# A change to a kernel

A Trainium2 kernel in Tile for eight cores. Each change is traced through the code before it is run; then its result is given, and at the end why.

## The inputs

From the reference program:

~~~python
D_MODEL = 1024
BATCH = 1
SEQ = 256
DEPTH = 1
SSM_EXPAND = 2
D_INNER = SSM_EXPAND * D_MODEL
SSM_HEAD_DIM = 64
SSM_HEADS = D_INNER // SSM_HEAD_DIM
SSM_GROUPS = 4
SSM_STATE = 128
SSM_CONV = 4
SSM_CHUNK = 128
D_CONV = D_INNER + 2 * SSM_GROUPS * SSM_STATE
ATT_HEADS = 16
ATT_HEAD_DIM = 64
ATT_KV_GROUPS = 4
ATT_HPG = ATT_HEADS // ATT_KV_GROUPS
ATT_WIDTH = ATT_HEADS * ATT_HEAD_DIM
KV_WIDTH = ATT_KV_GROUPS * ATT_HEAD_DIM
CMP_BLOCK = 32
CMP_STRIDE = 16
CMP_HIDDEN = 256
SLC_BLOCK = 64
SLC_TOPK = 16
WINDOW = 512
ATT_Q_BLOCK = 64
FORCE_BONUS = 1000.0
N_BRANCH = 2
EPS = 1e-6
NEG_INF = -1e30
IN_SIZES = (D_INNER, D_CONV, SSM_HEADS, ATT_WIDTH, 6 * KV_WIDTH, 3 * ATT_HEADS, ATT_WIDTH, N_BRANCH * D_MODEL)
IN_SPLITS = tuple(int(v) for v in np.cumsum(IN_SIZES)[:-1])
IN_TOTAL = int(sum(IN_SIZES))
kernel_name = 'hybrid_ssd_nsa_griffin_block'
_drawn_inputs = setup_float32
def setup_float32(seed: int = 0) -> dict:
    key = jax.random.key(0)
    ks = jax.random.split(key, 24)
    nl = DEPTH
    def nrm(k, shape, sd):
        return jax.random.normal(k, shape, jnp.float32) * sd
    dt0 = jnp.exp(jax.random.uniform(ks[9], (nl, SSM_HEADS), jnp.float32, math.log(1e-3), math.log(1e-1)))
    fan_cmp = CMP_BLOCK * ATT_HEAD_DIM
    return {
        'x': nrm(ks[0], (BATCH, SEQ, D_MODEL), 1.0),
        'c': nrm(ks[1], (BATCH, D_MODEL), 1.0),
        'w_ada': nrm(ks[2], (nl, D_MODEL, 3 * D_MODEL), 0.5 * D_MODEL ** -0.5),
        'b_ada': nrm(ks[3], (nl, 3 * D_MODEL), 0.01),
        'g_pre': 1.0 + nrm(ks[4], (nl, D_MODEL), 0.05),
        'g_post': 1.0 + nrm(ks[5], (nl, D_MODEL), 0.05),
        'w_in': nrm(ks[6], (nl, D_MODEL, IN_TOTAL), D_MODEL ** -0.5),
        'conv_w': nrm(ks[7], (nl, SSM_CONV, D_CONV), SSM_CONV ** -0.5),
        'conv_b': nrm(ks[8], (nl, D_CONV), 0.01),
        'dt_bias': dt0 + jnp.log(-jnp.expm1(-dt0)),
        'a_log': jnp.log(jax.random.uniform(ks[10], (nl, SSM_HEADS), jnp.float32, 1.0, 16.0)),
        'd_skip': 1.0 + nrm(ks[11], (nl, SSM_HEADS), 0.1),
        'g_ssm_norm': 1.0 + nrm(ks[12], (nl, D_INNER), 0.05),
        'w_ssm_out': nrm(ks[13], (nl, D_INNER, D_MODEL), D_INNER ** -0.5),
        'cmp_pos_k': nrm(ks[14], (nl, CMP_BLOCK, ATT_HEAD_DIM), 0.1),
        'cmp_w1_k': nrm(ks[15], (nl, fan_cmp, CMP_HIDDEN), fan_cmp ** -0.5),
        'cmp_w2_k': nrm(ks[16], (nl, CMP_HIDDEN, ATT_HEAD_DIM), CMP_HIDDEN ** -0.5),
        'cmp_pos_v': nrm(ks[17], (nl, CMP_BLOCK, ATT_HEAD_DIM), 0.1),
        'cmp_w1_v': nrm(ks[18], (nl, fan_cmp, CMP_HIDDEN), fan_cmp ** -0.5),
        'cmp_w2_v': nrm(ks[19], (nl, CMP_HIDDEN, ATT_HEAD_DIM), CMP_HIDDEN ** -0.5),
        'w_nsa_out': nrm(ks[20], (nl, ATT_WIDTH, D_MODEL), ATT_WIDTH ** -0.5),
        'w_out': nrm(ks[21], (nl, D_MODEL, D_MODEL), D_MODEL ** -0.5),
    }
def setup_float32(seed=0):
    import zlib
    import numpy as np
    out = dict(_drawn_inputs(seed))
    spreads = {}
    factors = {'b_ada': 4.38,
     'conv_b': 8.0,
     'd_skip': 2.923,
     'g_ssm_norm': 2.891,
     'cmp_pos_k': 64.0,
     'cmp_pos_v': 6.157,
     'cmp_w1_k': 5.192,
     'cmp_w2_k': 5.071}
    for name, (base, spread) in spreads.items():
        noise = np.random.default_rng([zlib.crc32(name.encode()), seed]).standard_normal(out[name].shape)
        drawn = base * np.exp(spread * noise) if base else spread * noise
        out[name] = jnp.asarray(drawn.astype(out[name].dtype))
    for name, factor in factors.items():
        out[name] = (out[name] * factor).astype(out[name].dtype)
    return out
def setup_inputs():
    return {k: jnp.asarray(v).astype(jnp.bfloat16) for k, v in setup_float32(0).items()}
~~~

## The kernel

This version passes the check below. Parts that the changes do not touch are left out, as marked.

~~~python
from contextlib import ExitStack
import ml_dtypes
import numpy as np
import concourse.bass as bass
from concourse import mybir
BF = mybir.dt.bfloat16
F32 = mybir.dt.float32
ACT = mybir.ActivationFunctionType
ALU = mybir.AluOpType
AX = mybir.AxisListType
ALL = ("core_a", "core_b", "hbm")
GROUPS = [list(range(8))]
EPS = 1e-6
def input_shard_spec():
    return {
        "w_ada": (None, None, ALL),
        "b_ada": (None, ALL),
        "dt_bias": (None, ALL),
        "a_log": (None, ALL),
        "d_skip": (None, ALL),
        "g_ssm_norm": (None, ALL),
        "w_ssm_out": (None, ALL, None),
# ... lines 23 to 28 left out
def _bf(a):
    return np.ascontiguousarray(np.asarray(a, np.float32).astype(ml_dtypes.bfloat16))
def _consts():
    i = np.arange(128)
    k, l = i[:, None], i[None, :]
    ident = (k == l).astype(np.float32)
# ... lines 35 to 64 left out
    kaug[:, :512] = np.tile(np.arange(256), 2)
# ... lines 66 to 72 left out
def kernel(tc, ins, outs):
    nc = tc.nc
    V, S, G, P, SY = nc.vector, nc.scalar, nc.gpsimd, nc.tensor, nc.sync
# ... lines 76 to 82 left out
    ET = mybir.EngineType
    order = {ET.PE, ET.Activation, ET.DVE, ET.SP, ET.Pool}
    with ExitStack() as st:
# ... lines 86 to 91 left out
        def T(shape, dt, name):
            return sb.tile(shape, dt, name=name)
        def pp():
            return psp.tile([128, 256], F32, name="pp", tag="pp")
        def big(shape, dt):
            return psb.tile(shape, dt, name="big", tag="big")
        def mm(shape, dt):
            return psm.tile(shape, dt, name="mm", tag="mm")
        ada = T([128, 8, 3], F32, "ada")
        kva = T([64, 8, 272], BF, "kva")
        hg = T([128, 8, 60], BF, "hg")
# ... lines 103 to 111 left out
        sem_of = {t.name: cc.sems[i] for i, t in enumerate(shared)}
        def exchange(out, in_, pattern="R p f -> S p R f", kind="repeat", view=None):
            sem = sem_of[out.name]
            dst = out[:] if view is None else view
            inc = cc.remote_dma_broadcast_einops(dst, in_, remote_sem=sem, **{kind: pattern})
            cc.wait_inc(sem, inc, acquire=[dst])
# ... lines 118 to 121 left out
        pid = SY.partition_id()
        pidg = G.partition_id()
        pidv = V.partition_id()
# ... lines 125 to 134 left out
        ident = T([128, 128], BF, "ident")
        vc8 = T([8, 128], BF, "vc8")
        S.dma_start(out=vc8[:], in_=ins["c"][0].rearrange("(k p) -> k p", p=128))
        S.dma_start(out=ident[:], in_=ident_d[:, :])
        bada = T([1, 384], BF, "bada")
        S.dma_start(out=bada[:], in_=ins["b_ada"][:, :])
        vt_in = T([34, 128], BF, "vt_in")
        S.dma_start(out=vt_in[0:8, :], in_=ins["g_pre"][0].rearrange("(k p) -> k p", p=128))
# ... lines 143 to 151 left out
        G.dma_start(out=vt_in[8:16, :], in_=ins["g_post"][0].rearrange("(k p) -> k p", p=128))
        G.dma_start(out=vt_in[32:34, :], in_=ins["g_ssm_norm"][0].rearrange("(k p) -> k p", p=128))
        pos_in = T([4, 128], BF, "pos_in")
        G.dma_start(out=pos_in[:, 0:64], in_=ins["cmp_pos_k"][0])
        G.dma_start(out=pos_in[:, 64:128], in_=ins["cmp_pos_v"][0])
        win = ins["w_in"][0].rearrange("(k p) n -> p k n", p=128)
# ... lines 158 to 162 left out
        def load(out, in_, ahead=6):
            d = SY.dma_start(out=out, in_=in_)
            if out.free_size() * out.partition_size() < 60000:
                return
            if len(flight) >= ahead:
                tc.add_manual_dep(d.ins, flight[-ahead].ins.name, sync_dep, reason="bounded queue")
            flight.append(d)
        def load_halves(out, in_, ahead=6):
            n = out.shape[1] // 2
            for q in range(2):
                load(out[:, n * q : n * q + n], in_[:, n * q : n * q + n], ahead)
        w_kvc = T([128, 8, 64], BF, "w_kvc")
        kv_off = 6176 + (pid % 2) * 256 + g * 64
        load(w_kvc[:], win[:, :, bass.ds(kv_off, 64)])
        w_t = T([128, 8, 10], BF, "w_t")
        load(w_t[:, :, 0:4], win[:, :, bass.ds(pid * 4 + 5120, 4)])
        dtb = T([128, 4], BF, "dtb")
        load(dtb[:], ins["dt_bias"][0:1, :].broadcast_to([128, 4]))
        alog = T([128, 4], BF, "alog")
        load(alog[:], ins["a_log"][0:1, :].broadcast_to([128, 4]))
        w_kk = T([128, 8, 2, 64], BF, "w_kk")
        w_q = T([128, 8, 128], BF, "w_q")
        load_halves(w_q, win[:, :, bass.ds(pid * 128 + 5152, 128)])
        qaT = T([66, 2, 256], BF, "qaT")
        kaT = T([66, 528], BF, "kaT")
        load(qaT[64:66], qaug_d[bass.ds(pid, 1), :, :, :])
        load(kaT[64:66, :], kaug_d[:, :])
        for b in range(2):
            load(w_kk[:, :, b, :], kvv[:, :, 1 + b, 0, bass.ds(g, 1), :])
        ct = T([128, 930], BF, "ct")
        load(ct[:], ct_d[:, :])
        cb = T([1, 512], BF, "cb")
        load(cb[:, 0:256], ins["conv_b"][:, bass.ds(pid * 256, 256)])
        load(
            cb[:, 256:512].rearrange("o (a n) -> o a n", a=2),
            ins["conv_b"][:, 2048:3072].rearrange("o (a g n) -> o a g n", a=2, g=4)[:, :, bass.ds(g, 1), :],
        )
        w_bc = [T([128, 8, 128], BF, f"w_bc{a}") for a in range(2)]
        for a in range(2):
            for q in range(2):
                load(w_bc[a][:, 4 * q : 4 * q + 4], bcv[:, 4 * q : 4 * q + 4, a, bass.ds(g, 1), :])
        w1 = {}
        w2 = {}
        for n in "kv":
            w1[n] = T([128, 2, 256], BF, "w1" + n)
            load(w1[n][:], ins["cmp_w1_" + n][0].rearrange("(i p) h -> p i h", p=128))
            w2[n] = T([128, 2, 64], BF, "w2" + n)
            load(w2[n][:], ins["cmp_w2_" + n][0].rearrange("(a p) d -> p a d", p=128))
        w_xs = T([128, 8, 256], BF, "w_xs")
        for q in range(2):
            load(w_xs[:, 4 * q : 4 * q + 4], win[:, 4 * q : 4 * q + 4, bass.ds(pid * 256 + 2048, 256)])
        w_vv = T([128, 8, 2, 64], BF, "w_vv")
        w_z = T([128, 8, 256], BF, "w_z")
        load_halves(w_z, win[:, :, bass.ds(pid * 256, 256)])
        for b in range(2):
            load(w_vv[:, :, b, :], kvv[:, :, 1 + b, 1, bass.ds(g, 1), :])
        load(w_t[:, :, 4:10], win[:, :, bass.ds(pid * 6 + 7712, 6)])
        w_za = T([128, 8, 128], BF, "w_za")
        load_halves(w_za, win[:, :, bass.ds(pid * 128 + 7760, 128)])
        w_so = T([128, 2, 1024], BF, "w_so")
        load_halves(w_so, ins["w_ssm_out"][0].rearrange("(j p) n -> p j n", p=128))
        w_mg = [T([128, 8, 128], BF, f"w_mg{a}") for a in range(2)]
        for a in range(2):
            load_halves(w_mg[a], mgv[:, :, a, bass.ds(pid, 1), :])
        w_no = T([128, 8, 128], BF, "w_no")
        load_halves(w_no, ins["w_nsa_out"][0].rearrange("(k p) n -> p k n", p=128))
        et = T([8, 2, 128], BF, "et")
        load(et[:], e_d[:, :, :])
        bst = T([128, 128], F32, "bst")
        load(bst[:], bs_d[:, :])
        xq = T([128, 256], BF, "xq")
        for j in range(4):
            load(
                xq[32 * j : 32 * j + 32, :],
                ins["x"][0][bass.ds(pid * 32, 32), 256 * j : 256 * j + 256],
            )
        T0, SL, NEGM, MCB = ct[:, 0:256], ct[:, 256:384], ct[:, 384:512], ct[:, 512:896]
        ones = ct[:, 128:256]
        qa = [qaT[:, h, :] for h in range(2)]
        ka = [kaT[:, 256 * b : 256 * b + 256] for b in range(2)]
        kca = kaT[:, 512:528]
        wps = psa.tile([128, 256], F32, name="acc", tag="acc")
        def warm(n):
            for _ in range(n):
                P.matmul(wps[:], dum[:, 0:128], dum[:], start=True, stop=True)
        warm(15)
        identf = T([128, 128], F32, "identf")
        G.tensor_copy(identf[:], ident[:])
        onerow = T([1, 256], BF, "onerow")
        V.memset(onerow[:], 1.0)
# ... lines 253 to 259 left out
        junk2 = T([128, 1024], BF, "junk2")
        V.tensor_tensor_reduce(junk2[:], x[:, 0, :], x[:, 0, :], 1.0, 0.0, ALU.mult, ALU.add, accum_out=ssx[:, 0:1])
        S.activation(junk[:], x[:, 1, :], ACT.Square, accum_out=ssx[:, 1:2])
        cps = mm([128, 8], BF)
        P.transpose(cps[:], vc8[:], ident[0:8, 0:8])
        cT = T([128, 8], BF, "cT")
        V.tensor_copy(cT[:], cps[:])
        msx = T([128, 2], F32, "msx")
        V.tensor_scalar(msx[:], ssx[:], 1.0 / 1024, EPS, ALU.mult, ALU.add)
        rsx = T([128, 2], F32, "rsx")
        G.tensor_tensor(rsx[:], msx[:], mhalf[:, 0:2], ALU.pow)
# ... lines 271 to 288 left out
        vt = T([128, 34], F32, "vt")
        V.tensor_copy(vt[:], vps[:])
        diag = T([128, 16, 128], BF, "diag")
        def dg(ti, t):
            return (t * 2 + ti) if ti < 2 else (8 + t * 2 + ti - 2)
        def mkdiag(ti):
            for t in range(4):
                i = dg(ti, t)
                (G if ti < 2 else V).tensor_scalar(diag[:, i, :], ident[:], vt[:, 16 + i : 17 + i], None, ALU.mult)
        for ti in (2, 3, 0, 1):
            mkdiag(ti)
        dsk = T([128, 2], BF, "dsk")
# ... lines 301 to 313 left out
        adaf = ada[:].rearrange("p r f -> p (r f)")
# ... lines 315 to 317 left out
        for k in range(8):
# ... lines 319 to 321 left out
            else:
                S.activation(hT[:, k, :], src, ACT.Identity, bias=adaf[:, k : k + 1], scale=s1[:, k : k + 1])
        def projT(w, ps=None):
            ps = pp() if ps is None else ps
            for k in range(8):
                P.matmul(ps[:], w(k), hT[:, k, :], start=(k == 0), stop=(k == 7))
            return ps
        def small(lo, hi):
            tps = mm([128, 2, 6], F32)
            for c in range(2):
                for k in range(8):
                    P.matmul(tps[:, c, 0 : hi - lo], hT[:, k, 128 * c : 128 * c + 128], w_t[:, k, lo:hi], start=(k == 0), stop=(k == 7))
            return tps[:, :, 0 : hi - lo]
        def conv_in(w, ti, dve=False):
            ps = projT(w)
            if dve:
                V.tensor_copy(uc[ti][:, 3:259], ps[:])
            else:
                S.activation(uc[ti][:, 3:259], ps[:], ACT.Copy)
        def conv(ti):
            ps2 = mm([128, 256], F32)
            for t in range(4):
                P.matmul(ps2[:], diag[:, dg(ti, t), :], uc[ti][:, t : t + 256], start=(t == 0), stop=False)
            P.matmul(ps2[:], cb[:, 128 * ti : 128 * ti + 128], onerow[:], start=False, stop=True)
            th = wk.tile([128, 256], F32, name="th", tag="th")
            S.activation(th[:], ps2[:], ACT.Tanh, scale=0.5)
            o = T([128, 256], BF, f"cv{ti}")
            V.scalar_tensor_tensor(o[:], th[:], 1.0, ps2[:], ALU.add, ALU.mult)
            return o
        def silu2(ps, name):
            th = wk.tile([128, 256], F32, name="th", tag="th")
            S.activation(th[:], ps[:], ACT.Tanh, scale=0.5)
            zs = T([128, 256], BF, name)
            V.scalar_tensor_tensor(zs[:], th[:], 1.0, ps[:], ALU.add, ALU.mult)
            return zs
        pps = mm([64, 8], BF)
        for ni in range(2):
            P.transpose(pps[:, 4 * ni : 4 * ni + 4], pos_in[:, 64 * ni : 64 * ni + 64], ident[0:4, 0:4])
        posT = T([64, 8], F32, "posT")
        kvps = pp()
        for k in range(8):
            P.matmul(kvps[0:64, :], w_kvc[:, k, :], hT[:, k, :], start=(k == 0), stop=(k == 7))
        kvraw = T([64, 256], BF, "kvraw")
        S.activation(kvraw[:], kvps[0:64, :], ACT.Copy)
        exchange(kva, kvraw[:], view=kva[:, :, 0:256])
        dps = small(0, 4)
        dtr = T([128, 2, 4], F32, "dtr")
        V.tensor_tensor(dtr[:], dps, dtb[:].unsqueeze(1).broadcast_to([128, 2, 4]), ALU.add)
        dt = T([128, 2, 4], F32, "dt")
        S.activation(dt[:], dtr[:], ACT.Softplus)
        aexp = T([128, 4], F32, "aexp")
        S.activation(aexp[:], alog[:], ACT.Exp)
        qps = projT(lambda k: w_q[:, k, :])
        V.tensor_scalar(qa[0][0:64, :], qps[0:64, :], 0.125, None, ALU.mult)
        V.tensor_scalar(qa[1][0:64, :], qps[64:128, :], 0.125, None, ALU.mult)
        V.tensor_copy(posT[:], pps[:])
        dth = T([128, 2, 4], F32, "dth")
        V.tensor_scalar(dth[:], dt[:], 0.5, None, ALU.mult)
        adt = T([128, 2, 4], F32, "adt")
        V.scalar_tensor_tensor(adt[:], dt[:], -1.0, aexp[:].unsqueeze(1).broadcast_to([128, 2, 4]), ALU.mult, ALU.mult)
        slm = T([128, 2, 4, 128], BF, "slm")
        tr1 = T([128, 4, 128], BF, "tr1")
        def seg_in(c, hs):
            for h in hs:
                (G if c else V).tensor_scalar(slm[:, c, h, :], SL, adt[:, c, h : h + 1], None, ALU.mult)
                if c == 0:
                    S.activation(tr1[:, h, :], T0[:, 0:128], ACT.Copy, scale=adt[:, 1, h : h + 1])
        dec0 = T([128, 4, 256], BF, "dec0")
        dec1 = T([128, 4, 128], BF, "dec1")
        def seg0(hp):
            sg = big([128, 2, 256], F32)
            for q in range(2):
                h = 2 * hp + q
                P.matmul(sg[:, q, :], slm[:, 0, h, :], T0, start=True, stop=False)
                P.matmul(sg[:, q, 128:256], ones, tr1[:, h, :], start=False, stop=True)
            S.activation(dec0[:, 2 * hp : 2 * hp + 2, :], sg[:], ACT.Exp)
        dskh = T([128, 2], F32, "dskh")
        G.tensor_scalar(dskh[:], dsk[:], 0.5, None, ALU.mult)
        ddiag = T([128, 2, 128], BF, "ddiag")
        for j in range(2):
            G.tensor_scalar(ddiag[:, j, :], ident[:], dskh[:, j : j + 1], None, ALU.mult)
        seg_in(1, range(4))
        kps = projT(lambda k: w_kk[:, k].rearrange("p a d -> p (a d)"))
        S.activation(ka[0][0:64, :], kps[0:64, :], ACT.Copy)
        S.activation(ka[1][0:64, :], kps[64:128, :], ACT.Copy)
        Pm = T([128, 2, 2, 2, 256], BF, "Pm")
        Pc = T([128, 2, 2, 16], BF, "Pc")
        rs = T([128, 2, 2, 3], F32, "rs")
        nmx = T([128, 2, 2, 2], F32, "nmx")
        nmc = T([128, 2, 2], F32, "nmc")
        cf = T([128, 2, 2, 3], F32, "cf")
        def score(h, c):
            n = 128 * (c + 1)
            sp = big([128, 2, 256], F32)
            for b in range(2):
                P.matmul(sp[:, b, 0:n], qa[h][:, 128 * c : 128 * c + 128], ka[b][:, 0:n], start=True, stop=False)
                P.matmul(sp[:, b, n - 128 : n], ident[:], NEGM, start=False, stop=True)
            V.tensor_reduce(nmx[:, c, h, :], sp[:, :, 0:n], AX.X, ALU.max, negate=True)
            for b in range(2):
                S.activation(Pm[:, c, h, b, 0:n], sp[:, b, 0:n], ACT.Exp, bias=nmx[:, c, h, b : b + 1], accum_out=rs[:, c, h, 1 + b : 2 + b])
        def cf_scale(h):
            V.reciprocal(cf[:, :, h, 1:3], rs[:, :, h, 1:3])
            V.scalar_tensor_tensor(cf[:, :, h, 1:3], gsig[:, :, h, 1:3], 1.0, cf[:, :, h, 1:3], ALU.add, ALU.mult)
            for c in range(2):
                for b in range(2):
                    n = 128 * (c + 1)
                    V.tensor_scalar(Pm[:, c, h, b, 0:n], Pm[:, c, h, b, 0:n], cf[:, c, h, 1 + b : 2 + b], None, ALU.mult)
        M0 = T([128, 4, 256], BF, "M0")
        M1 = T([128, 4, 128], BF, "M1")
        def mask0(j):
            V.tensor_tensor(M0[:, 2 * j : 2 * j + 2], dec0[:, 2 * j : 2 * j + 2], cbm[:, 0:256].unsqueeze(1).broadcast_to([128, 2, 256]), ALU.mult)
        def mask1(eng, j):
            eng.tensor_tensor(M1[:, 2 * j : 2 * j + 2], dec1[:, 2 * j : 2 * j + 2], cbm[:, 256:384].unsqueeze(1).broadcast_to([128, 2, 128]), ALU.mult)
        conv_in(lambda k: w_bc[0][:, k, :], 2, dve=True)
        score(0, 0)
        conv_in(lambda k: w_bc[1][:, k, :], 3, dve=True)
        bT = conv(2)
        score(0, 1)
        KK = {n: T([128, 2, 4, 15], BF, "KK" + n) for n in "kv"}
        for ni, n in enumerate("kv"):
            src = kva[:, ni:8:2, bass.ds(pidv * 4, 240)].rearrange("p g (j u) -> p u g j", u=16)
            for q in range(2):
                pos = posT[:, 4 * ni + q : 4 * ni + q + 3 : 2].unsqueeze(2).unsqueeze(3).broadcast_to([64, 2, 4, 15])
                V.tensor_tensor(KK[n][64 * q : 64 * q + 64], src[:, q : q + 3 : 2], pos, ALU.add)
        cT2 = conv(3)
        hps = mm([128, 4, 4, 15], F32)
        for ni, n in enumerate("kv"):
            for a in range(2):
                for i in range(2):
                    P.matmul(hps[:, :, 2 * a + ni, :], w1[n][:, i, 128 * a : 128 * a + 128], KK[n][:, i], start=(i == 0), stop=(i == 1))
        hsb = T([128, 4, 2, 60], BF, "hsb")
        S.activation(hsb[:], hps[:].rearrange("p g a j -> p g (a j)").unsqueeze(2).broadcast_to([128, 4, 2, 60]), ACT.Copy)
        exchange(hg, hsb[:].rearrange("p g q f -> p (g q) f"), "R p S f -> S p R f", "rearrange")
        seg_in(0, (0, 1))
        conv_in(lambda k: w_xs[:, k, 0:128], 0)
        score(1, 0)
        conv_in(lambda k: w_xs[:, k, 128:256], 1)
        xs0 = conv(0)
        seg_in(0, (2, 3))
        score(1, 1)
        cbps = mm([128, 384], F32)
        P.matmul(cbps[:, 0:256], bT[:, 0:128], cT2[:], start=True, stop=True)
        P.matmul(cbps[:, 256:384], bT[:, 128:256], cT2[:, 128:256], start=True, stop=True)
        cbm = T([128, 384], BF, "cbm")
        V.tensor_tensor(cbm[:], cbps[:], MCB, ALU.mult)
        seg0(0)
        xs1 = conv(1)
        xsT = [xs0, xs1]
        seg0(1)
        sg = big([128, 4, 128], F32)
        for h in range(4):
            P.matmul(sg[:, h, :], slm[:, 1, h, :], T0[:, 0:128], start=True, stop=True)
        S.activation(dec1[:], sg[:], ACT.Exp)
        mask0(0)
        mask1(G, 1)
        gps = small(4, 10)
        gsig = T([128, 2, 2, 3], F32, "gsig")
        S.activation(gsig[:].rearrange("p c h b -> p c (h b)"), gps, ACT.Tanh, scale=0.5)
        vtps = projT(lambda k: w_vv[:, k].rearrange("p a d -> p (a d)"))
        vT = T([128, 256], BF, "vT")
        S.activation(vT[:], vtps[:], ACT.Copy)
        xtp = big([128, 2, 256], BF)
        for j in range(2):
            for c in range(2):
                P.transpose(xtp[:, c, 128 * j : 128 * j + 128], xsT[j][:, 128 * c : 128 * c + 128], ident[:])
        mask1(V, 0)
        mask0(1)
        xdt = T([128, 2, 4, 64], BF, "xdt")
        for c in range(2):
            V.tensor_tensor(
                xdt[:, c], xtp[:, c, :].rearrange("p (h d) -> p h d", h=4),
                dth[:, c, :].unsqueeze(2).broadcast_to([128, 4, 64]), ALU.mult,
            )
        z0ps = projT(lambda k: w_z[:, k, 0:128])
        cf_scale(0)
        hsum = mm([128, 60], F32)
        for r in range(8):
            P.matmul(hsum[:], ident[:], hg[:, r, :], start=(r == 0), stop=(r == 7))
        hth = T([128, 60], F32, "hth")
        S.activation(hth[:], hsum[:], ACT.Tanh, scale=0.5)
        zs0 = silu2(z0ps, "zs0")
        hid = T([128, 2, 2, 15], BF, "hid")
        V.scalar_tensor_tensor(hid[:].rearrange("p a n j -> p (a n j)"), hth[:], 1.0, hsum[:], ALU.add, ALU.mult)
        z1ps = projT(lambda k: w_z[:, k, 128:256])
        cvps = mm([64, 80], F32)
        for a in range(2):
            P.matmul(cvps[:, 0:15], w2["k"][:, a, :], hid[:, a, 0, :], start=(a == 0), stop=(a == 1))
        for a in range(2):
            P.matmul(cvps[0:15, 16:80], hid[:, a, 1, :], w2["v"][:, a, :], start=(a == 0), stop=(a == 1))
        V.tensor_scalar(kca[0:64, 0:15], cvps[:, 0:15], 0.5, None, ALU.mult)
        vcs = T([15, 64], BF, "vcs")
        V.tensor_scalar(vcs[:], cvps[0:15, 16:80], 0.5, None, ALU.mult)
        cf_scale(1)
        zs1 = silu2(z1ps, "zs1")
        zsl = [zs0, zs1]
        gsh = T([128, 2], F32, "gsh")
        G.tensor_scalar(gsh[:], vt[:, 32:34], 0.5, None, ALU.mult)
        y2 = T([128, 2, 256], BF, "y2")
        yn = T([128, 2, 256], BF, "yn")
        sq = T([128, 2, 256], BF, "sq")
        def ssd(j):
            yp = psa.tile([128, 256], F32, name="acc", tag="acc")
            for q in range(2):
                h = 2 * j + q
                o = yp[64 * q : 64 * q + 64, :]
                P.matmul(o, ddiag[:, j, 64 * q : 64 * q + 64], xsT[j][:], start=True, stop=False)
                P.matmul(o, xdt[:, 0, h, :], M0[:, h, :], start=False, stop=False)
                P.matmul(o[:, 128:256], xdt[:, 1, h, :], M1[:, h, :], start=False, stop=True)
            V.tensor_tensor(y2[:, j, :], yp[:], zsl[j][:], ALU.mult)
            S.activation(sq[:, j, :], y2[:, j, :], ACT.Square)
        pts = []
        def ptrans(h):
            ptp = big([128, 2, 384], BF)
            for b in range(2):
                P.transpose(ptp[:, b, 0:128], Pm[:, 0, h, b, 0:128], ident[:])
                P.transpose(ptp[:, b, 128:256], Pm[:, 1, h, b, 0:128], ident[:])
                P.transpose(ptp[:, b, 256:384], Pm[:, 1, h, b, 128:256], ident[:])
            pt = wk.tile([128, 2, 384], BF, name="pt", tag="pt")
            S.activation(pt[:], ptp[:], ACT.Copy) if h == 0 else V.tensor_copy(pt[:], ptp[:])
            pts.append(pt)
        ssd(0)
        ptrans(0)
        ssd(1)
        for j in range(2):
            V.tensor_scalar(yn[:, j, :], y2[:, j, :], gsh[:, j : j + 1], None, ALU.mult)
        scp = mm([128, 2, 2, 16], F32)
        for c in range(2):
            for h in range(2):
                P.matmul(scp[:, c, h, 0:15], qa[h][:, 128 * c : 128 * c + 128], kca[:, 0:15], start=True, stop=False)
                P.matmul(scp[:, c, h, 0:15], ident[:], ct[:, 896 + 16 * c : 896 + 16 * c + 15], start=False, stop=True)
        V.tensor_reduce(nmc[:], scp[:, :, :, 0:15], AX.X, ALU.max, negate=True)
        for c in range(2):
            for h in range(2):
                S.activation(Pc[:, c, h, 0:15], scp[:, c, h, 0:15], ACT.Exp, bias=nmc[:, c, h : h + 1], accum_out=rs[:, c, h, 0:1])
        vps2 = mm([128, 2, 128], BF)
        for c in range(2):
            P.transpose(vps2[:, c, :], vT[:, 128 * c : 128 * c + 128], ident[:])
        vv = T([128, 2, 128], BF, "vv")
        S.activation(vv[:], vps2[:], ACT.Copy)
        V.reciprocal(cf[:, :, :, 0], rs[:, :, :, 0])
        V.scalar_tensor_tensor(cf[:, :, :, 0], gsig[:, :, :, 0], 1.0, cf[:, :, :, 0], ALU.add, ALU.mult)
        V.tensor_tensor(cf[:, :, :, 0], cf[:, :, :, 0], ct[:, 928:930].unsqueeze(2).broadcast_to([128, 2, 2]), ALU.mult)
        V.tensor_tensor(Pc[:, :, :, 0:15], Pc[:, :, :, 0:15], cf[:, :, :, 0:1].broadcast_to([128, 2, 2, 15]), ALU.mult)
        zaps = projT(lambda k: w_za[:, k, :])
        ptrans(1)
        zas = silu2(zaps, "zas")
        pctp = mm([15, 2, 256], BF)
        for c in range(2):
            for h in range(2):
                P.transpose(pctp[:, h, 128 * c : 128 * c + 128], Pc[:, c, h, 0:15], ident[:])
        pct = T([15, 2, 256], BF, "pct")
        S.activation(pct[:], pctp[:], ACT.Copy)
        ssp = mm([128, 2], F32)
        for c in range(2):
            for j in range(2):
                P.matmul(ssp[:, c : c + 1], sq[:, j, 128 * c : 128 * c + 128], ones[:, 0:1], start=(j == 0), stop=(j == 1))
        ssr = T([128, 2], F32, "ssr")
        ssr_i = S.activation(ssr[:], ssp[:], ACT.Copy)
        exchange(ssg, ssr[:])
        op = psa.tile([128, 256], F32, name="acc", tag="acc")
        for h in range(2):
            pt = pts[h]
            o = op[64 * h : 64 * h + 64, :]
            P.matmul(o, vcs[:], pct[:, h, :], start=True, stop=False)
            for b in range(2):
                P.matmul(o, vv[:, 0, 64 * b : 64 * b + 64], pt[:, b, 0:256], start=False, stop=False)
                P.matmul(o[:, 128:256], vv[:, 1, 64 * b : 64 * b + 64], pt[:, b, 256:384], start=False, stop=(b == 1))
        on = T([128, 256], BF, "on")
        V.scalar_tensor_tensor(on[:], op[:], 0.25, zas[:], ALU.mult, ALU.mult)
        exchange(og, on[:])
        w_o = T([128, 8, 1024], BF, "w_o")
        w_ov = ins["w_out"][0].rearrange("(k p) n -> p k n", p=128)
        for q in range(8):
            load(w_o[:, q : q + 1], w_ov[:, q : q + 1], 3)
        ys = T([128, 8, 2, 128], BF, "ys")
        def ypart(c, mh):
            ps = big([128, 4, 128], F32)
            for j in range(2):
                P.matmul(ps[:].rearrange("p s m -> p (s m)"), yn[:, j, 128 * c : 128 * c + 128], w_so[:, j, 512 * mh : 512 * mh + 512], start=(j == 0), stop=(j == 1))
            dst = ys[:, 4 * mh : 4 * mh + 4, c, :]
            if mh == 0:
                S.activation(dst, ps[:], ACT.Copy)
            else:
                V.tensor_copy(dst, ps[:])
# ... lines 606 to 608 left out
        ypart(1, 1)
        exchange(yr, ys[:].rearrange("p s c m -> p s (c m)"), "R p S f -> S p R f", "rearrange")
        mgs = []
        for a in range(2):
            mps = projT(lambda k: w_mg[a][:, k, :])
            t = T([128, 256], F32, f"mgs{a}")
            S.activation(t[:], mps[:], ACT.Tanh, scale=0.5)
            mgs.append(t)
        msb = T([128, 4, 2], F32, "msb")
        V.tensor_tensor(msb[:], ssg[:, 0:8:2, :], ssg[:, 1:8:2, :], ALU.add)
        V.tensor_scalar(msb[:], msb[:], 1.0 / 2048, EPS, ALU.mult, ALU.add)
        rsb = T([128, 4, 2], F32, "rsb")
        G.tensor_tensor(rsb[:].rearrange("p a b -> p (a b)"), msb[:].rearrange("p a b -> p (a b)"), mhalf[:], ALU.pow)
        dgr = T([128, 4, 2, 128], BF, "dgr")
        for a in range(4):
            for c in range(2):
                if c == 0:
                    S.activation(dgr[:, a, c, :], ident[:], ACT.Copy, scale=rsb[:, a, c : c + 1])
                else:
                    V.tensor_scalar(dgr[:, a, c, :], ident[:], rsb[:, a, c : c + 1], None, ALU.mult)
        ggc = T([128, 8], BF, "ggc")
        V.tensor_tensor(ggc[:], adaf[:, 16:24], vt[:, 8:16], ALU.mult)
        ggp = mm([8, 128], BF)
        P.transpose(ggp[:], ggc[:], ident[:])
        ggr = T([8, 128], BF, "ggr")
        S.activation(ggr[:], ggp[:], ACT.Copy)
        ggbp = mm([128, 256], F32)
        ggb = T([128, 256], F32, "ggb")
        for hf in range(2):
            P.matmul(ggbp[:, 128 * hf : 128 * hf + 128], et[:, hf, :], ggr[:], start=True, stop=True)
        S.activation(ggb[:], ggbp[:], ACT.Copy)
        nps = pp()
        for k in range(8):
            P.matmul(nps[:], w_no[:, k, :], og[:, k, :], start=(k == 0), stop=(k == 7))
        m1 = T([128, 256], BF, "m1")
        V.scalar_tensor_tensor(m1[:], mgs[1][:], 1.0, nps[:], ALU.add, ALU.mult)
        exchange(m1x, m1[:].rearrange("p (s t) -> p s t", s=8), "R p S f -> S p R f", "rearrange")
        yps = big([128, 256], F32)
        for c in range(2):
            for r in range(8):
                P.matmul(yps[:, 128 * c : 128 * c + 128], yr[:, r, 128 * c : 128 * c + 128], dgr[:, r // 2, c, :], start=(r == 0), stop=(r == 7))
        m0 = T([128, 256], BF, "m0")
        V.scalar_tensor_tensor(m0[:], mgs[0][:], 1.0, yps[:], ALU.add, ALU.mult)
        exchange(m0x, m0[:].rearrange("p (s t) -> p s t", s=8), "R p S f -> S p R f", "rearrange")
        ops = psa.tile([128, 256], F32, name="acc", tag="acc")
        for i, mx in enumerate((m1x, m0x)):
            for k in range(8):
                for j in range(4):
                    P.matmul(ops[32 * j : 32 * j + 32, :], mx[:, k, :], w_o[:, k, 256 * j : 256 * j + 256], start=(i == 0 and k == 0), stop=(i == 1 and k == 7), tile_position=(0, 32 * j))
        sso = T([128, 1], F32, "sso")
        S.activation(junk[:, 0:256], ops[:], ACT.Square, accum_out=sso[:])
        t0 = T([128, 256], F32, "t0")
        V.tensor_tensor(t0[:], ops[:], ggb[:], ALU.mult)
        stp = mm([128, 1], F32)
        P.matmul(stp[:], bst[:], sso[:], start=True, stop=True)
        mso = T([128, 1], F32, "mso")
        V.tensor_scalar(mso[:], stp[:], 1.0 / 1024, 4.0 * EPS, ALU.mult, ALU.add)
        rso = T([128, 1], F32, "rso")
        G.tensor_tensor(rso[:], mso[:], mhalf[:, 0:1], ALU.pow)
        fo = T([128, 256], BF, "fo")
        V.scalar_tensor_tensor(fo[:], t0[:], rso[:], xq[:], ALU.mult, ALU.add)
        ov = outs[0][0].rearrange("(r t) (j c) -> j t r c", t=32, j=4)
        for i in range(2):
            exchange(fg[i], fo[64 * i : 64 * i + 64, :])
        for j in range(4):
            (SY, S)[j % 2].dma_start(out=ov[j], in_=fg[j // 2][32 * (j % 2) : 32 * (j % 2) + 32])
~~~

## The check

Each version is built for the chip and then run in the instruction-level simulator with its race detector on. The run must end, and the outputs must be finite and agree with the reference within bounds. A version can fail by a data race, a semaphore race, a deadlock, NaN or inf, wrong values, a read of memory that it has not written, or a refusal by the build. The simulator fills memory that was never written with NaN and refuses most reads of bytes that still belong to an earlier tile. Tile gives a tile its slot at its first write; tiles of one tag take their slots in the order in which the code first writes them, while other ready work may be reordered; a deadlock over slots is found when the kernel is built.

## Change 1, to the kernel above

~~~diff
--- before.py
+++ after.py
@@ -208,6 +208,7 @@
             load(w1[n][:], ins["cmp_w1_" + n][0].rearrange("(i p) h -> p i h", p=128))
             w2[n] = T([128, 2, 64], BF, "w2" + n)
             load(w2[n][:], ins["cmp_w2_" + n][0].rearrange("(a p) d -> p a d", p=128))
+        load(w_t[:, :, 4:10], win[:, :, bass.ds(pid * 6 + 7712, 6)])
         w_xs = T([128, 8, 256], BF, "w_xs")
         for q in range(2):
             load(w_xs[:, 4 * q : 4 * q + 4], win[:, 4 * q : 4 * q + 4, bass.ds(pid * 256 + 2048, 256)])
@@ -216,7 +217,6 @@
         load_halves(w_z, win[:, :, bass.ds(pid * 256, 256)])
         for b in range(2):
             load(w_vv[:, :, b, :], kvv[:, :, 1 + b, 1, bass.ds(g, 1), :])
-        load(w_t[:, :, 4:10], win[:, :, bass.ds(pid * 6 + 7712, 6)])
         w_za = T([128, 8, 128], BF, "w_za")
         load_halves(w_za, win[:, :, bass.ds(pid * 128 + 7760, 128)])
         w_so = T([128, 2, 1024], BF, "w_so")
@@ -384,8 +384,10 @@
         def seg_in(c, hs):
             for h in hs:
                 (G if c else V).tensor_scalar(slm[:, c, h, :], SL, adt[:, c, h : h + 1], None, ALU.mult)
-                if c == 0:
+                if c == 0 and h < 2:
                     S.activation(tr1[:, h, :], T0[:, 0:128], ACT.Copy, scale=adt[:, 1, h : h + 1])
+                elif c == 0:
+                    G.tensor_scalar(tr1[:, h, :], T0[:, 0:128], adt[:, 1, h : h + 1], None, ALU.mult)
         dec0 = T([128, 4, 256], BF, "dec0")
         dec1 = T([128, 4, 128], BF, "dec1")
         def seg0(hp):
@@ -395,11 +397,6 @@
                 P.matmul(sg[:, q, :], slm[:, 0, h, :], T0, start=True, stop=False)
                 P.matmul(sg[:, q, 128:256], ones, tr1[:, h, :], start=False, stop=True)
             S.activation(dec0[:, 2 * hp : 2 * hp + 2, :], sg[:], ACT.Exp)
-        dskh = T([128, 2], F32, "dskh")
-        G.tensor_scalar(dskh[:], dsk[:], 0.5, None, ALU.mult)
-        ddiag = T([128, 2, 128], BF, "ddiag")
-        for j in range(2):
-            G.tensor_scalar(ddiag[:, j, :], ident[:], dskh[:, j : j + 1], None, ALU.mult)
         seg_in(1, range(4))
         kps = projT(lambda k: w_kk[:, k].rearrange("p a d -> p (a d)"))
         S.activation(ka[0][0:64, :], kps[0:64, :], ACT.Copy)
@@ -432,88 +429,6 @@
             V.tensor_tensor(M0[:, 2 * j : 2 * j + 2], dec0[:, 2 * j : 2 * j + 2], cbm[:, 0:256].unsqueeze(1).broadcast_to([128, 2, 256]), ALU.mult)
         def mask1(eng, j):
             eng.tensor_tensor(M1[:, 2 * j : 2 * j + 2], dec1[:, 2 * j : 2 * j + 2], cbm[:, 256:384].unsqueeze(1).broadcast_to([128, 2, 128]), ALU.mult)
-        conv_in(lambda k: w_bc[0][:, k, :], 2, dve=True)
-        score(0, 0)
-        conv_in(lambda k: w_bc[1][:, k, :], 3, dve=True)
-        bT = conv(2)
-        score(0, 1)
-        KK = {n: T([128, 2, 4, 15], BF, "KK" + n) for n in "kv"}
-        for ni, n in enumerate("kv"):
-            src = kva[:, ni:8:2, bass.ds(pidv * 4, 240)].rearrange("p g (j u) -> p u g j", u=16)
-            for q in range(2):
-                pos = posT[:, 4 * ni + q : 4 * ni + q + 3 : 2].unsqueeze(2).unsqueeze(3).broadcast_to([64, 2, 4, 15])
-                V.tensor_tensor(KK[n][64 * q : 64 * q + 64], src[:, q : q + 3 : 2], pos, ALU.add)
-        cT2 = conv(3)
-        hps = mm([128, 4, 4, 15], F32)
-        for ni, n in enumerate("kv"):
-            for a in range(2):
-                for i in range(2):
-                    P.matmul(hps[:, :, 2 * a + ni, :], w1[n][:, i, 128 * a : 128 * a + 128], KK[n][:, i], start=(i == 0), stop=(i == 1))
-        hsb = T([128, 4, 2, 60], BF, "hsb")
-        S.activation(hsb[:], hps[:].rearrange("p g a j -> p g (a j)").unsqueeze(2).broadcast_to([128, 4, 2, 60]), ACT.Copy)
-        exchange(hg, hsb[:].rearrange("p g q f -> p (g q) f"), "R p S f -> S p R f", "rearrange")
-        seg_in(0, (0, 1))
-        conv_in(lambda k: w_xs[:, k, 0:128], 0)
-        score(1, 0)
-        conv_in(lambda k: w_xs[:, k, 128:256], 1)
-        xs0 = conv(0)
-        seg_in(0, (2, 3))
-        score(1, 1)
-        cbps = mm([128, 384], F32)
-        P.matmul(cbps[:, 0:256], bT[:, 0:128], cT2[:], start=True, stop=True)
-        P.matmul(cbps[:, 256:384], bT[:, 128:256], cT2[:, 128:256], start=True, stop=True)
-        cbm = T([128, 384], BF, "cbm")
-        V.tensor_tensor(cbm[:], cbps[:], MCB, ALU.mult)
-        seg0(0)
-        xs1 = conv(1)
-        xsT = [xs0, xs1]
-        seg0(1)
-        sg = big([128, 4, 128], F32)
-        for h in range(4):
-            P.matmul(sg[:, h, :], slm[:, 1, h, :], T0[:, 0:128], start=True, stop=True)
-        S.activation(dec1[:], sg[:], ACT.Exp)
-        mask0(0)
-        mask1(G, 1)
-        gps = small(4, 10)
-        gsig = T([128, 2, 2, 3], F32, "gsig")
-        S.activation(gsig[:].rearrange("p c h b -> p c (h b)"), gps, ACT.Tanh, scale=0.5)
-        vtps = projT(lambda k: w_vv[:, k].rearrange("p a d -> p (a d)"))
-        vT = T([128, 256], BF, "vT")
-        S.activation(vT[:], vtps[:], ACT.Copy)
-        xtp = big([128, 2, 256], BF)
-        for j in range(2):
-            for c in range(2):
-                P.transpose(xtp[:, c, 128 * j : 128 * j + 128], xsT[j][:, 128 * c : 128 * c + 128], ident[:])
-        mask1(V, 0)
-        mask0(1)
-        xdt = T([128, 2, 4, 64], BF, "xdt")
-        for c in range(2):
-            V.tensor_tensor(
-                xdt[:, c], xtp[:, c, :].rearrange("p (h d) -> p h d", h=4),
-                dth[:, c, :].unsqueeze(2).broadcast_to([128, 4, 64]), ALU.mult,
-            )
-        z0ps = projT(lambda k: w_z[:, k, 0:128])
-        cf_scale(0)
-        hsum = mm([128, 60], F32)
-        for r in range(8):
-            P.matmul(hsum[:], ident[:], hg[:, r, :], start=(r == 0), stop=(r == 7))
-        hth = T([128, 60], F32, "hth")
-        S.activation(hth[:], hsum[:], ACT.Tanh, scale=0.5)
-        zs0 = silu2(z0ps, "zs0")
-        hid = T([128, 2, 2, 15], BF, "hid")
-        V.scalar_tensor_tensor(hid[:].rearrange("p a n j -> p (a n j)"), hth[:], 1.0, hsum[:], ALU.add, ALU.mult)
-        z1ps = projT(lambda k: w_z[:, k, 128:256])
-        cvps = mm([64, 80], F32)
-        for a in range(2):
-            P.matmul(cvps[:, 0:15], w2["k"][:, a, :], hid[:, a, 0, :], start=(a == 0), stop=(a == 1))
-        for a in range(2):
-            P.matmul(cvps[0:15, 16:80], hid[:, a, 1, :], w2["v"][:, a, :], start=(a == 0), stop=(a == 1))
-        V.tensor_scalar(kca[0:64, 0:15], cvps[:, 0:15], 0.5, None, ALU.mult)
-        vcs = T([15, 64], BF, "vcs")
-        V.tensor_scalar(vcs[:], cvps[0:15, 16:80], 0.5, None, ALU.mult)
-        cf_scale(1)
-        zs1 = silu2(z1ps, "zs1")
-        zsl = [zs0, zs1]
         gsh = T([128, 2], F32, "gsh")
         G.tensor_scalar(gsh[:], vt[:, 32:34], 0.5, None, ALU.mult)
         y2 = T([128, 2, 256], BF, "y2")
@@ -539,11 +454,94 @@
             pt = wk.tile([128, 2, 384], BF, name="pt", tag="pt")
             S.activation(pt[:], ptp[:], ACT.Copy) if h == 0 else V.tensor_copy(pt[:], ptp[:])
             pts.append(pt)
+        conv_in(lambda k: w_bc[0][:, k, :], 2, dve=True)
+        score(0, 0)
+        KK = {n: T([128, 2, 4, 15], BF, "KK" + n) for n in "kv"}
+        for ni, n in enumerate("kv"):
+            src = kva[:, ni:8:2, bass.ds(pidv * 4, 240)].rearrange("p g (j u) -> p u g j", u=16)
+            for q in range(2):
+                pos = posT[:, 4 * ni + q : 4 * ni + q + 3 : 2].unsqueeze(2).unsqueeze(3).broadcast_to([64, 2, 4, 15])
+                V.tensor_tensor(KK[n][64 * q : 64 * q + 64], src[:, q : q + 3 : 2], pos, ALU.add)
+        conv_in(lambda k: w_bc[1][:, k, :], 3, dve=True)
+        bT = conv(2)
+        score(0, 1)
+        hps = mm([128, 4, 4, 15], F32)
+        for ni, n in enumerate("kv"):
+            for a in range(2):
+                for i in range(2):
+                    P.matmul(hps[:, :, 2 * a + ni, :], w1[n][:, i, 128 * a : 128 * a + 128], KK[n][:, i], start=(i == 0), stop=(i == 1))
+        hsb = T([128, 4, 2, 60], BF, "hsb")
+        S.activation(hsb[:], hps[:].rearrange("p g a j -> p g (a j)").unsqueeze(2).broadcast_to([128, 4, 2, 60]), ACT.Copy)
+        exchange(hg, hsb[:].rearrange("p g q f -> p (g q) f"), "R p S f -> S p R f", "rearrange")
+        cT2 = conv(3)
+        dskh = T([128, 2], F32, "dskh")
+        G.tensor_scalar(dskh[:], dsk[:], 0.5, None, ALU.mult)
+        ddiag = T([128, 2, 128], BF, "ddiag")
+        for j in range(2):
+            G.tensor_scalar(ddiag[:, j, :], ident[:], dskh[:, j : j + 1], None, ALU.mult)
+        seg_in(0, (0, 1))
+        conv_in(lambda k: w_xs[:, k, 0:128], 0)
+        score(1, 0)
+        conv_in(lambda k: w_xs[:, k, 128:256], 1)
+        gps = small(4, 10)
+        gsig = T([128, 2, 2, 3], F32, "gsig")
+        S.activation(gsig[:].rearrange("p c h b -> p c (h b)"), gps, ACT.Tanh, scale=0.5)
+        xs0 = conv(0)
+        seg_in(0, (2, 3))
+        score(1, 1)
+        cf_scale(0)
+        cbps = mm([128, 384], F32)
+        P.matmul(cbps[:, 0:256], bT[:, 0:128], cT2[:], start=True, stop=True)
+        P.matmul(cbps[:, 256:384], bT[:, 128:256], cT2[:, 128:256], start=True, stop=True)
+        cbm = T([128, 384], BF, "cbm")
+        V.tensor_tensor(cbm[:], cbps[:], MCB, ALU.mult)
+        seg0(0)
+        xs1 = conv(1)
+        xsT = [xs0, xs1]
+        seg0(1)
+        z0ps = projT(lambda k: w_z[:, k, 0:128])
+        mask0(0)
+        ptrans(0)
+        sg = big([128, 4, 128], F32)
+        for h in range(4):
+            P.matmul(sg[:, h, :], slm[:, 1, h, :], T0[:, 0:128], start=True, stop=True)
+        S.activation(dec1[:], sg[:], ACT.Exp)
+        mask1(G, 1)
+        zs0 = silu2(z0ps, "zs0")
+        hsum = mm([128, 60], F32)
+        for r in range(8):
+            P.matmul(hsum[:], ident[:], hg[:, r, :], start=(r == 0), stop=(r == 7))
+        hth = T([128, 60], F32, "hth")
+        S.activation(hth[:], hsum[:], ACT.Tanh, scale=0.5)
+        xtp = big([128, 2, 256], BF)
+        for j in range(2):
+            for c in range(2):
+                P.transpose(xtp[:, c, 128 * j : 128 * j + 128], xsT[j][:, 128 * c : 128 * c + 128], ident[:])
+        z1ps = projT(lambda k: w_z[:, k, 128:256])
+        xdt = T([128, 2, 4, 64], BF, "xdt")
+        for c in range(2):
+            V.tensor_tensor(
+                xdt[:, c], xtp[:, c, :].rearrange("p (h d) -> p h d", h=4),
+                dth[:, c, :].unsqueeze(2).broadcast_to([128, 4, 64]), ALU.mult,
+            )
+        mask1(V, 0)
+        mask0(1)
+        hid = T([128, 2, 2, 15], BF, "hid")
+        V.scalar_tensor_tensor(hid[:].rearrange("p a n j -> p (a n j)"), hth[:], 1.0, hsum[:], ALU.add, ALU.mult)
+        cvps = mm([64, 80], F32)
+        for a in range(2):
+            P.matmul(cvps[:, 0:15], w2["k"][:, a, :], hid[:, a, 0, :], start=(a == 0), stop=(a == 1))
+        for a in range(2):
+            P.matmul(cvps[0:15, 16:80], hid[:, a, 1, :], w2["v"][:, a, :], start=(a == 0), stop=(a == 1))
+        V.tensor_scalar(kca[0:64, 0:15], cvps[:, 0:15], 0.5, None, ALU.mult)
+        vcs = T([15, 64], BF, "vcs")
+        V.tensor_scalar(vcs[:], cvps[0:15, 16:80], 0.5, None, ALU.mult)
+        zs1 = silu2(z1ps, "zs1")
+        zsl = [zs0, zs1]
         ssd(0)
-        ptrans(0)
+        cf_scale(1)
+        zaps = projT(lambda k: w_za[:, k, :])
         ssd(1)
-        for j in range(2):
-            V.tensor_scalar(yn[:, j, :], y2[:, j, :], gsh[:, j : j + 1], None, ALU.mult)
         scp = mm([128, 2, 2, 16], F32)
         for c in range(2):
             for h in range(2):
@@ -553,17 +551,21 @@
         for c in range(2):
             for h in range(2):
                 S.activation(Pc[:, c, h, 0:15], scp[:, c, h, 0:15], ACT.Exp, bias=nmc[:, c, h : h + 1], accum_out=rs[:, c, h, 0:1])
-        vps2 = mm([128, 2, 128], BF)
-        for c in range(2):
-            P.transpose(vps2[:, c, :], vT[:, 128 * c : 128 * c + 128], ident[:])
-        vv = T([128, 2, 128], BF, "vv")
-        S.activation(vv[:], vps2[:], ACT.Copy)
+        vtps = projT(lambda k: w_vv[:, k].rearrange("p a d -> p (a d)"))
+        vT = T([128, 256], BF, "vT")
+        S.activation(vT[:], vtps[:], ACT.Copy)
+        ptrans(1)
         V.reciprocal(cf[:, :, :, 0], rs[:, :, :, 0])
         V.scalar_tensor_tensor(cf[:, :, :, 0], gsig[:, :, :, 0], 1.0, cf[:, :, :, 0], ALU.add, ALU.mult)
         V.tensor_tensor(cf[:, :, :, 0], cf[:, :, :, 0], ct[:, 928:930].unsqueeze(2).broadcast_to([128, 2, 2]), ALU.mult)
         V.tensor_tensor(Pc[:, :, :, 0:15], Pc[:, :, :, 0:15], cf[:, :, :, 0:1].broadcast_to([128, 2, 2, 15]), ALU.mult)
-        zaps = projT(lambda k: w_za[:, k, :])
-        ptrans(1)
+        vps2 = mm([128, 2, 128], BF)
+        for c in range(2):
+            P.transpose(vps2[:, c, :], vT[:, 128 * c : 128 * c + 128], ident[:])
+        vv = T([128, 2, 128], BF, "vv")
+        S.activation(vv[:], vps2[:], ACT.Copy)
+        for j in range(2):
+            V.tensor_scalar(yn[:, j, :], y2[:, j, :], gsh[:, j : j + 1], None, ALU.mult)
         zas = silu2(zaps, "zas")
         pctp = mm([15, 2, 256], BF)
         for c in range(2):
@@ -593,6 +595,17 @@
         w_ov = ins["w_out"][0].rearrange("(k p) n -> p k n", p=128)
         for q in range(8):
             load(w_o[:, q : q + 1], w_ov[:, q : q + 1], 3)
+        ggc = T([128, 8], BF, "ggc")
+        V.tensor_tensor(ggc[:], adaf[:, 16:24], vt[:, 8:16], ALU.mult)
+        ggp = mm([8, 128], BF)
+        P.transpose(ggp[:], ggc[:], ident[:])
+        ggr = T([8, 128], BF, "ggr")
+        S.activation(ggr[:], ggp[:], ACT.Copy)
+        ggbp = mm([128, 256], F32)
+        ggb = T([128, 256], F32, "ggb")
+        for hf in range(2):
+            P.matmul(ggbp[:, 128 * hf : 128 * hf + 128], et[:, hf, :], ggr[:], start=True, stop=True)
+        S.activation(ggb[:], ggbp[:], ACT.Copy)
         ys = T([128, 8, 2, 128], BF, "ys")
         def ypart(c, mh):
             ps = big([128, 4, 128], F32)
@@ -626,17 +639,6 @@
                     S.activation(dgr[:, a, c, :], ident[:], ACT.Copy, scale=rsb[:, a, c : c + 1])
                 else:
                     V.tensor_scalar(dgr[:, a, c, :], ident[:], rsb[:, a, c : c + 1], None, ALU.mult)
-        ggc = T([128, 8], BF, "ggc")
-        V.tensor_tensor(ggc[:], adaf[:, 16:24], vt[:, 8:16], ALU.mult)
-        ggp = mm([8, 128], BF)
-        P.transpose(ggp[:], ggc[:], ident[:])
-        ggr = T([8, 128], BF, "ggr")
-        S.activation(ggr[:], ggp[:], ACT.Copy)
-        ggbp = mm([128, 256], F32)
-        ggb = T([128, 256], F32, "ggb")
-        for hf in range(2):
-            P.matmul(ggbp[:, 128 * hf : 128 * hf + 128], et[:, hf, :], ggr[:], start=True, stop=True)
-        S.activation(ggb[:], ggbp[:], ACT.Copy)
         nps = pp()
         for k in range(8):
             P.matmul(nps[:], w_no[:, k, :], og[:, k, :], start=(k == 0), stop=(k == 7))
~~~

### Trace

1. Hunks in order.
 - Load of `w_t[:, :, 4:10]` moves ahead of `w_xs`, on the SY queue.
 - `seg_in`: `tr1` for heads 2 and 3 moves from ScalarE to GpSimd.
 - `dskh`/`ddiag` leave their old place and return after `conv(3)`.
 - The block from `conv_in(... 2 ...)` to `zsl` moves below the definitions of `ssd` and `ptrans`. Within it, KK and the `hg` exchange come earlier; `gps`/`gsig`, `cf_scale(0)`, `z0ps` and `ptrans(0)` come earlier; `mask1` and `xdt` shift. Tags touched: pp, big, mm, th, pt.
 - `cf_scale(1)` and `zaps` go between the two `ssd` calls; `yn`, `vtps`/`vT` and `vps2`/`vv` go later.
 - `ggc`..`ggb` moves before `ys`; mm tag, two tiles.

2. Does the moved load disturb the bounded queue? `load` returns early when the size is below 60000; here it is 128·8·6 = 6144, so nothing enters `flight`, and the manual dependencies pair the same transfers as before. The reader `small(4, 10)` is traced after the load. `small(0, 4)` reads columns 0:4, written by the separate earlier load. Closed.

3. Is the new GpSimd instruction legal? `G.tensor_scalar(tr1[:, h, :], T0[:, 0:128], adt[:, 1, h : h + 1], ...)`: `T0` is `ct[:, 0:256]` in SBUF, and `adt` and `tr1` come from `T`, also SBUF. The Trainium skill's PSUM page bars GpSimd only from PSUM. The branches: `seg_in(1, range(4))` takes neither; `seg_in(0, (0, 1))` has h 0, 1 on S; `seg_in(0, (2, 3))` has h 2, 3 on G. All four `tr1` heads are written before `seg0(0)` and `seg0(1)` read them, and the cross-engine dependency follows the tile. The bf16 value is the same product.

4. Are names bound and bytes written before use?
 - `cf_scale(0)` needs `gsig`, assigned after the second `w_xs` `conv_in`, and `rs[:, :, 0, 1:3]`, from `score(0, 0)` and `score(0, 1)`. Both precede it.
 - `ptrans(0)` reads `Pm` of head 0 after that scaling. `cf_scale(1)` follows `score(1, 0)` and `score(1, 1)`, and `ptrans(1)` follows `cf_scale(1)`. `pts` receives head 0, then head 1.
 - `mask0(0)` needs `cbm` and `dec0[:, 0:2]`, from `seg0(0)`. `mask1` needs `dec1`, whose Exp is traced before either call. `mask0(1)` follows `seg0(1)`.
 - `ssd(0)` needs `ddiag`, `xsT`, `xdt`, M0, M1 and `zsl`; all precede it. `ddiag` needs `dsk`, whose tile line is far above (its writer is left out).
 - KK reads `posT` and `kva`, both written before the block.
 - `yn` needs `gsh` and both y2 halves, and precedes `ypart`. `vv` precedes the `op` loop.

5. Can the pp ring close a cycle? Code order: w_xs twice, `z0ps`, `z1ps`, `zaps`, `vtps`, then `mps`. `z0ps` is read by `zs0` before `z1ps`, and `z1ps` by `zs1` before `zaps`. Only `zaps` is held across a later tile: `vtps` comes before `zas = silu2(zaps, "zas")`. The pool's depth is in left-out lines. Take one slot: `vtps` waits for the two readers of `zaps`, which by data need `zaps` and a `th` slot. Earlier `th` tiles are released by their own `scalar_tensor_tensor`, none needing `vtps`. By data alone, engine order left out, no cycle even at one slot.

6. The mm ring: `conv(2)`, `hps`, `conv(3)`, `gps`, `conv(0)`, `cbps`, `conv(1)`, `hsum`, `cvps`, `scp`, `vps2`, `pctp`, `ssp`, `ggp`, `ggbp`. `hsum` is held until `hid`, which is before `cvps`; between them there are big and pp tiles but no mm tile. `gps` is freed by the Tanh. `ggp` is freed by the `ggr` copy before `ggbp` is written. Each release depends only on earlier tiles.

7. The big ring: score(1, 1), seg0(0), seg0(1), `ptp` of head 0, `sg`, `xtp`, `ptp` of head 1. `ptp` of head 0 waits for `gsig` and head-0 scores, all upstream; its copy needs a `pt` slot, the first of that tag. Head 1's `pt` is second; by data alone, engine order left out, with one slot it waits for `op` h = 0, which needs `vcs`, `pct`, `vv` and `pts[0]`, none of them from `pts[1]`. That holds for the acc ring too: `wps`, yp, yp, `op`, `ops`, unchanged in order.

8. Could the earlier `hg` exchange wait across cores on something later? Each core sends `hsb`, produced from `hps`, KK and `w1`. No GpSimd work now behind it (`ddiag`, `tr1` heads 2 and 3) feeds `hsb`. The order of exchanges stays kva, hg, ssg, og, yr; each has its own semaphore by `sem_of`, and `hg` is still written once.

9. Accumulation flags: within `hps`, `cvps` and `ggbp` the groups still run one after another in a bank, so a later start clears bits of finished groups only. The gate block reads `adaf`, `vt`, `ident` and `et`, all set earlier, and `ggb` is read later at `t0`.

10. Forecast: no fault found. The riskiest new access is `ptrans(0)` reading `Pm` so early, closed by `cf_scale(0)` standing after `gsig` and the scores. Residual doubt lies in the pool depths of left-out lines. The version should pass.

Verdict before the run: it passes the check (chance of passing: 90 in 100).

### Result

The version passed the check.

## Why change 1 passed

A near version read memory that it had not written, or went out of bounds:

~~~text
concourse.bass_interp.WorkerFailure: Worker process crashed during simulation: 1 (exit code 1), 2 (exit code 1), 3 (exit code 1), 4 (exit code 1), 5 (exit code 1), 6 (exit code 1), 7 (exit code 1), 8 (exit code 1)
Worker 1 raised RuntimeError: Attempt to read data for sbuf tensor M0_457 (id: 89) accessed memory that's uninitialized
(The other workers' errors are in this exception's `raised`, and on stderr.)
~~~

From that version to this one:

~~~diff
--- before.py
+++ after.py
@@ -526,4 +526,5 @@
             )
         mask1(V, 0)
+        mask0(1)
         hid = T([128, 2, 2, 15], BF, "hid")
         V.scalar_tensor_tensor(hid[:].rearrange("p a n j -> p (a n j)"), hth[:], 1.0, hsum[:], ALU.add, ALU.mult)
~~~

The place where the near version broke is `M0`, while the SSD block moves. `mask0(j)` writes heads `2 * j` and `2 * j + 1` only, so the tile `[128, 4, 256]` needs two calls: `mask0(0)` fills heads 0 and 1, `mask0(1)` heads 2 and 3. `ssd(j)` reads `M0[:, h, :]` with `h = 2 * j + q`, so `ssd(1)` reads heads 2 and 3.

In this version `mask0(0)` stands after `seg0(0)` and `z0ps`, and `mask0(1)` after `mask1(V, 0)`. Both are traced after `cbm` and after the `seg0` call that fills their half of `dec0`, and before either `ssd` call. Tile then makes the matmuls wait for those writes.

The near version differs by the line `mask0(1)` alone. Without it nothing writes heads 2 and 3. The message names `M0_457` as uninitialized; the reading instruction is not named, but in the code only the `ssd(1)` matmuls `P.matmul(o, xdt[:, 0, h, :], M0[:, h, :], ...)` touch those heads. The rule applied here, that the bytes of `M0` must have been written before they are read, comes from the message and the check. In the kernel before the change the same call stands after `mask1(V, 0)`.

On a chip. No chip run of this version is shown, and a pass in the simulator leaves that open.

The trace in hindsight. Step 4 decided it: it places `mask0(1)` after `seg0(1)` and counts M0 among the tiles complete before `ssd(0)`, though it does not split M0 by head. Step 10 named `ptrans(0)` as the riskiest access; the near run shows the `M0` halves were another weak place. Steps 5 to 7 reasoned about rings whose depths are in left-out lines; the pass settles that the build found no slot deadlock. Step 4 also left the writer of `dsk` unseen, and the run shows no unwritten read there.

To carry over. When a change moves a block whose helper fills one tile by parts, list each call of the helper with the range it writes, and match every range read further on to such a call.
